# A change to a kernel

A Trainium2 kernel in raw Bass. Each change is traced through the code before it is run; then its result is given, and at the end why.

## The inputs

From the reference program:

~~~python
D_MODEL = 1024
BATCH = 1
SEQ = 256
DEPTH = 2
HEAD_DIM = 64
N_RET = 6
N_NSA = 6
N_KV = 2
HPG = N_NSA // N_KV
N_GM = 4
GM_DIM = 64
RET_W = N_RET * HEAD_DIM
NSA_W = N_NSA * HEAD_DIM
GM_W = N_GM * GM_DIM
MIX_W = RET_W + NSA_W + GM_W
RET_CHUNK = 128
CMP_LEN = 32
CMP_STRIDE = 16
SEL_BLOCK = 64
N_SEL = 16
WINDOW = 512
Q_BLOCK = 128
GM_CHUNK = 128
N_BUCKETS = 32
MAX_DISTANCE = 128
ROPE_THETA = 10000.0
D_FF = -(-8 * D_MODEL // (3 * 256)) * 256
SPLIT_SIZES = (RET_W, RET_W, RET_W, RET_W, NSA_W, 3 * 2 * N_KV * HEAD_DIM, 3 * N_NSA, 2 * GM_W)
IN_W = sum(SPLIT_SIZES)
EPS = 1e-6
BIG = 1e9
NEG = -1e30
N_EVEN = (DEPTH + 1) // 2
N_ODD = DEPTH // 2
HGRN_DIM = D_MODEL // 2
HGRN_HEAD_DIM = 128
HGRN_HEADS = HGRN_DIM // HGRN_HEAD_DIM
HGRN_CHUNK = 64
S5_DIM = D_MODEL - HGRN_DIM
S5_GROUP = 16
S5_GROUPS = S5_DIM // S5_GROUP
S5_STATE = 64
S5_DT_MIN = 1e-3
S5_DT_MAX = 1e-1
EVEN_IN = 4 * HGRN_DIM + S5_DIM
MLA_HEADS = 8
MLA_Q_RANK = 384
MLA_KV_RANK = 256
CONV_W = 3
def setup_inputs(seed=0):
    out = dict(first_inputs(seed))
    for name, value in second_inputs(seed + 1).items():
        if name != "x":
            out[name + "_2"] = value
    return out
def setup_inputs(seed=0):
    import zlib
    import numpy as np
    out = dict(_drawn_inputs(seed))
    spreads = {}
    factors = {'nsa_q_gain': 8.0,
     'nsa_k_gain': 8.0,
     'gm_b': 5.1,
     'norm_mix_g_2': 3.899,
     'norm_ffn_g_2': 3.883,
     'final_norm_g_2': 8.285,
     'hgrn_norm_g_2': 8.0,
     's5_a_re_2': 64.0,
     's5_a_im_2': 47.624,
     's5_log_dt_2': 50.2,
     's5_b_re_2': 64.0,
     's5_b_im_2': 64.0,
     's5_c_re_2': 64.0,
     's5_c_im_2': 64.0,
     's5_b_glu_2': 25.153,
     'mla_q_norm_g_2': 8.0,
     'mla_kv_norm_g_2': 8.0,
     'ffn_conv_b_2': 5.701}
    for name, (base, spread) in spreads.items():
        noise = np.random.default_rng([zlib.crc32(name.encode()), seed]).standard_normal(out[name].shape)
        drawn = base * np.exp(spread * noise) if base else spread * noise
        out[name] = __import__('jax').numpy.asarray(drawn.astype(out[name].dtype))
    for name, factor in factors.items():
        out[name] = (out[name] * factor).astype(out[name].dtype)
    return out
~~~

## The kernel

This version passes the check below. Parts that the changes do not touch are left out, as marked.

~~~python
from contextlib import ExitStack
import numpy as np
import concourse.bass as bass
from concourse import mybir
F32 = mybir.dt.float32
F32R = mybir.dt.float32r
I32 = mybir.dt.int32
ALU = mybir.AluOpType
ACT = mybir.ActivationFunctionType
AX_X = mybir.AxisListType.X
P = 128
T = 256
NT = T // P
D = 1024
KC = D // P
DEPTH = 2
HD = 64
NH = 6
HPG = 3
RET_W = NH * HD
IN_W = 3218
O_RQ, O_RK, O_RV, O_RG = 0, RET_W, 2 * RET_W, 3 * RET_W
O_NQ = 4 * RET_W
O_KV = O_NQ + RET_W
O_NG = O_KV + 768
O_GM = O_NG + 18
GM_W = 256
NCMP = 15
CMP_LEN, CMP_STRIDE = 32, 16
# ... lines 30 to 34 left out
COLS = 512
# ... lines 36 to 40 left out
HC = 64
# ... lines 42 to 53 left out
def shape_constants():
    f = np.float32
    p = np.arange(P)
    ident = np.eye(P, dtype=f)
# ... lines 58 to 69 left out
    decay = dec[:, :P, :].transpose(1, 0, 2).astype(f)
# ... lines 71 to 89 left out
        self.own, self.others = {}, {}
    def made(self, sem):
        self.own[sem.name] = self.own.get(sem.name, 0) + 1
        return self.own[sem.name]
    def next(self, sem, n=1):
        self.others[sem.name] = self.others.get(sem.name, 0) + n
        return self.others[sem.name]
# ... lines 97 to 99 left out
    def turn(self):
        return self.free[self.n % len(self.free)], self.n // len(self.free)
    def fill(self, name):
        self.at[name] = self.n
        self.n += 1
        return self.bank(name)
    def bank(self, name):
        return self.t[:, self.at[name] % len(self.full), :]
    def fills(self, name):
        return self.full[self.at[name] % len(self.full)], 1
    def filled(self, name):
        return self.full[self.at[name] % len(self.full)], self.at[name] // len(self.full) + 1
    def frees(self, name):
        return self.free[self.at[name] % len(self.free)], 1
    def freed(self, name):
        return self.free[self.at[name] % len(self.free)], self.at[name] // len(self.free) + 1
class Weights:
# ... lines 117 to 123 left out
    def load(self, name):
        slot = len(self.pieces) % len(self.landed)
        self.count[slot] += 16 * len(self.manifest[name][1])
        self.pieces.append([name, slot, self.count[slot], None])
        return self.landed[slot], self.count[slot]
    def plain(self):
        name, slot = self.pieces[-1][:2]
        return self.raw[:, slot, 0:self.size(name)]
    def release(self, sem, value):
        self.pieces[-1][3] = (sem, value)
# ... lines 134 to 152 left out
def build(nc, a, out):
    ctx = ExitStack()
    with ctx:
# ... lines 156 to 161 left out
        rows = sb("rows", [P, NT, D])
        hTh = sb("hTh", [P, KC, T], F32R)
        hTl = sb("hTl", [P, KC, T], F32R)
        NRAW, NPAIR, PIECE = 3, 3, 2048
        wraw = sb("wraw", [P, NRAW, PIECE])
        wpair = sb("wpair", [P, NPAIR, 2, PIECE], F32R)
        ident = sb("ident", [P, P])
# ... lines 169 to 182 left out
        ss = sb("ss", [P, 64])
        rs = sb("rs", [P, 64])
# ... lines 185 to 191 left out
        arena = sb("arena", [P, ARENA])
# ... lines 193 to 201 left out
        proj = c1("p (t n) -> p t n", NT * IN_W, t=NT)
        decay = c1("p (h n) -> p h n", NH * T, h=NH)
        bias = c1("p (h n) -> p h n", NH * 3 * P, h=NH)
        peT = c1("p (j k) -> p j k", 2 * DEPTH * CMP_LEN, rows=HD, j=2 * DEPTH)
        gains = c1("p (l k d) -> p l k d", DEPTH * 4 * HD, l=DEPTH, k=4)
        gmws = c1("p (l g n) -> p l g n", DEPTH * 4 * P, l=DEPTH, g=4)
        cw2 = c1("p (j n) -> p j n", DEPTH * 2 * HD, rows=HD, j=2 * DEPTH)
        qk = c1(None, 6 * T)
        qTr, kTr = (qk[:, k * 3 * T:(k + 1) * 3 * T].rearrange("p (b n) -> p b n", b=3) for k in range(2))
        probs = [qk[:, 0:512], qk[:, 512:1024], proj[:, 0, 0:512], proj[:, 1, 0:512]]
# ... lines 212 to 214 left out
        blocks = c1(None, 2 * CMP_LEN * 30)
        blk = blocks[0:HD].rearrange("p (j l n) -> p j l n", j=2, l=CMP_LEN)
        pcT = blocks[0:16, 0:NT * NH * P].rearrange("p (q n) -> p q n", q=NT * NH)
        onehot, line = blocks[0:NBUCKET + 1, 0:LINE], blocks[0:NH, LINE:2 * LINE]
        aT = proj[0:HD, :, 0:512].rearrange("p j (g n) -> p j g n", g=2)
        turned = c1(None, 1536)
        sT = turned.rearrange("p (b n) -> p b n", b=4)
        pT = turned.rearrange("p (b n) -> p b n", b=3)
        qn = c1("p (t n) -> p t n", NT * RET_W, t=NT)
        kn = c1("p (t n) -> p t n", NT * 256, t=NT)
        wsT = c1("p (g n) -> p g n", 4 * P, g=4)
        vn = c1("p (t n) -> p t n", NT * GM_W, t=NT)
        h1 = c1("p (j n) -> p j n", 2 * 30, rows=HD, j=2)
        kc = c1(None, 256, rows=16)
        kcn = c1(None, P, rows=16)
        s_c = c1("p (q n) -> p q n", NT * NH * NCMP, q=NT * NH)
# ... lines 231 to 241 stand in the diff
        sinT = c2("p (i n) -> p i n", ST * T, i=ST)
        eg = c2("p (t n) -> p t n", NT * 1024, t=NT)
        qTe = c2("p (h n) -> p h n", HG * T, h=HG)
        lf = c2("p (h n) -> p h n", HG * T, h=HG)
        key = c2("p (h n) -> p h n", HG * T, h=HG)
# ... lines 247 to 294 left out
        acc = Banks(accum, [sem(f"acc_full{i}") for i in range(4)], [sem(f"acc_free{i}") for i in range(4)])
        wk = Banks(work, [sem(f"work_full{i}") for i in range(4)], [sem(f"work_free{i}") for i in range(4)])
# ... lines 297 to 299 left out
        def panel(name, w, k, cols):
            c0, c1_ = cols
# ... lines 302 to 315 left out
        IN_COLS = [(c, min(c + COLS, IN_W)) for c in range(0, IN_W, COLS)]
# ... lines 317 to 357 left out
        S = {n: sem(n) for n in names}
        W = Weights(wraw, wpair, [sem(f"raw_in{i}") for i in range(NRAW)], S["w_low"], man)
# ... lines 360 to 363 left out
        def vec(at, n, src, slot=0):
# ... lines 365 to 397 left out
        def _(pe):
            ln, own = Counts(), S["pe_chain"]
            mm = nc.tensor.matmul
            tr = nc.tensor.transpose
# ... lines 402 to 421 left out
            def rows_by(name, width):
                b = []
                for t in range(NT):
                    pe.wait_ge(*acc.turn())
                    b.append(acc.fill(name + (t,)))
                per = min(KC, PIECE // width)
                for u in range(KC // per):
                    pe.wait_ge(*W.parts((name, u)))
                    w = [m.rearrange("p (c n) -> p c n", c=per) for m in W.pair()]
                    for t in range(NT):
                        for k in range(per):
                            c = u * per + k
                            i = mm3(b[t][:, 0:width], hT_at(c, slice(t * P, (t + 1) * P)), [m[:, k, :] for m in w], c == 0, c == KC - 1)
                        if u == KC // per - 1:
                            i.then_inc(*acc.fills(name + (t,)))
                    if u < KC // per - 1:
                        piece_used(i)
                    else:
                        W.used(*acc.filled(name + (NT - 1,)))
# ... lines 441 to 454 left out
            def ffn(n, tag):
# ... lines 456 to 460 left out
                def gate_up(f):
                    pe.wait_ge(*wk.turn())
                    b = wk.fill(("gu", tag, f))
                    pe.wait_ge(*W.parts(("gu", tag, f)))
# ... lines 465 to 470 left out
                def down(s):
                    pe.wait_ge(*W.parts(("dn", tag, s)))
                    w = [m.rearrange("p (c n) -> p c n", c=FSTEP) for m in W.pair()]
                    pe.wait_ge(S["hid_ready"], ln.next(S["hid_ready"], FSTEP))
                    for t in range(NT):
                        x_ = slice(t * P, (t + 1) * P)
# ... lines 477 to 483 left out
                    if s < NSTEP - 1:
                        i.then_inc(S["down_done"], 1)
                        W.used(S["down_done"], (NSTEP - 1) * tag + s + 1)
                    else:
                        W.used(*acc.filled(("y", tag, 3)))
# ... lines 489 to 497 left out
            for k, n in enumerate((NVEC, 88, 88)):
                pe.wait_ge(*wk.turn())
                b = wk.fill(("vec", k))
                tr(b[:, 0:n], vraw[0:n, k, :], ident[0:n, 0:n]).then_inc(*wk.fills(("vec", k)))
            pe.wait_ge(*wk.turn())
            b = wk.fill(("pe",))
            tr(b[0:HD, 0:P], peraw, ident[:]).then_inc(*wk.fills(("pe",)))
            pe.wait_ge(*wk.turn())
            b = wk.fill(("line",))
# ... lines 507 to 514 stand in the diff
                        pe.wait_ge(*wk.turn())
                        b = wk.fill(("rT", l, t, k))
                        for q in range(3):
# ... lines 518 to 523 stand in the diff
                    o.append(acc.fill(("ro", l, t)))
                def ret_out(h):
                    pe.wait_ge(*wk.freed(("rs", l, h)))
                    s = sT[:, h % 4, :]
                    e = slice(h * HD, (h + 1) * HD)
                    v = [proj[:, t, O_RV + h * HD:O_RV + (h + 1) * HD] for t in range(NT)]
                    i = mm(o[0][:, e], s[:, 0:P], v[0], start=True, stop=True)
                    if h == NH - 1:
                        i.then_inc(*acc.fills(("ro", l, 0)))
                    mm(o[1][:, e], s[:, P:2 * P], v[0], start=True, stop=False)
                    i = mm(o[1][:, e], s[:, 2 * P:3 * P], v[1], start=False, stop=True)
                    if h == NH - 1:
# ... lines 536 to 559 stand in the diff
                    b = wk.fill(("nqT", l, t))
                    for q in range(3):
                        i = tr(b[:, q * P:(q + 1) * P], qn[:, t, q * P:(q + 1) * P], ident[:])
                    i.then_inc(*wk.fills(("nqT", l, t)))
                pe.wait_ge(*wk.turn())
                b = wk.fill(("nkT", l))
                for br in range(2):
                    for t in range(NT):
                        i = tr(b[:, (br * NT + t) * P:(br * NT + t + 1) * P], kn[:, t, br * P:(br + 1) * P], ident[:])
                i.then_inc(*wk.fills(("nkT", l)))
                pe.wait_ge(*wk.turn())
                b = wk.fill(("wsT", l))
# ... lines 572 to 587 stand in the diff
                for j in range(2):
                    for g in range(2):
                        c = (j * 2 + g) * HD
                        i = mm(b[0:NCMP, c:c + HD], h1[:, j, g * NCMP:(g + 1) * NCMP], cw2[:, 2 * l + j, :], start=True, stop=True)
                i.then_inc(*wk.fills(("kc", l)))
# ... lines 593 to 595 left out
                for g in range(4):
                    i = mm(b[:, g * P:(g + 1) * P].rearrange("p (t n) -> p t n", t=NT), wsT[:, g, :],
                           vn[:, :, g * HD:(g + 1) * HD], start=True, stop=True)
# ... lines 599 to 602 left out
                tr(b[:, 0:NCMP], kcn[0:NCMP, :], ident[0:NCMP, 0:NCMP]).then_inc(*wk.fills(("kcT", l)))
                pe.wait_ge(*wk.freed(("nkT", l)))
                pe.wait_ge(*wk.freed(("kcT", l)))
                for g in range(2):
                    pe.wait_ge(*wk.turn())
                    b = wk.fill(("sc", l, g))
                    r = slice(HD * g, HD * g + HD)
                    for t in range(NT):
                        for q in range(HPG):
                            c = (t * HPG + q) * 16
                            i = mm(b[:, c:c + NCMP], qTn[r, q, t * P:(t + 1) * P], kTc[r, 0:NCMP], start=True, stop=True)
# ... lines 614 to 616 left out
                def score(n):
                    t, h = steps[n]
                    g, q = h // HPG, h % HPG
                    r = slice(HD * g, HD * g + HD)
# ... lines 621 to 695 left out
            for g in (1, 0, 2, 3, 4):
# ... lines 697 to 699 left out
                for q in range(2):
                    pe.wait_ge(*acc.turn())
                    b = acc.fill(("even", g, q))
                    pe.wait_ge(*W.parts((("even", g), q)))
# ... lines 704 to 738 left out
            for n in range(NCH):
# ... lines 740 to 742 left out
                for h in range(HG):
                    dst = o[t][po:po + HC, h * P:(h + 1) * P]
# ... lines 745 to 856 left out
            for n in range(len(steps) + LAG + 1):
                if n < len(steps):
# ... lines 859 to 864 left out
                    mm(b[:, 0:K], qrT[r, h // 2, t * P:(t + 1) * P], krT[r, 0:K], start=False, stop=True).then_inc(*wk.fills(("ms", n)))
# ... lines 866 to 894 left out
        def _(act):
            ln, own = Counts(), S["act_chain"]
            fn = nc.scalar.activation
            def norm():
                for t in range(NT):
                    act.wait_ge(S["x_ready"], ln.next(S["x_ready"]))
                    fn(rows[:, t, :], x[:, t, :], ACT.Square, accum_out=ss[:, t:t + 1]).then_inc(S["norm_sums"], 1)
            highs = [0]
            def split_high(n):
                for k in range(highs[0], min(highs[0] + n, len(W.split))):
                    act.wait_ge(*W.loaded(k))
                    if k >= NPAIR:
                        act.wait_ge(*W.emptied(k))
                    fn(W.pair(k)[0], W.source(k), ACT.Copy).then_inc(S["w_high"], 1)
                    highs[0] = k + 1
            def hT_high(n, t, q):
                act.wait_ge(*wk.freed(("T", n, t, q)))
                fn(hTh[:, 4 * q:4 * q + 4, t * P:(t + 1) * P], stage[:, q, :].rearrange("p (k n) -> p k n", k=4), ACT.Copy).then_inc(S["hT_high"], 1)
# ... lines 913 to 917 left out
            def mixed_high(l):
                for t in range(NT):
                    for q in range(2):
                        act.wait_ge(*wk.filled(("T", ("mixed", l), t, q)))
                        b = wk.bank(("T", ("mixed", l), t, q)).rearrange("p (k n) -> p k n", k=4)
                        fn(hTh[:, 4 * q:4 * q + 4, t * P:(t + 1) * P], b, ACT.Copy).then_inc(S["hT_high"], 1)
# ... lines 924 to 938 left out
            def ffn(n, tag):
                normed_high(n)
                v = vecs[:, tag - 1, :] if tag >= 2 else None
                for s in range(NSTEP):
# ... lines 943 to 946 left out
                    for f in chunks:
# ... lines 948 to 951 left out
                        if tag < 2:
                            fn(sg[:, f % 4, :], b[:, 0:T], ACT.Silu).then_inc(S["act_silu"], 1)
                        else:
                            fn(sg[:, f % 4, :], b[:, 0:T], ACT.Identity, scale=v[:, 44 + f:45 + f], bias=v[:, 66 + f:67 + f]).then_inc(S["conv_in"], 1)
                    if tag >= 2:
                        for f in chunks:
                            act.wait_ge(S["conv_done"], ln.next(S["conv_done"]))
                            fn(sg[:, f % 4, :], sg[:, f % 4, :], ACT.Silu).then_inc(S["act_silu"], 1)
                    split_high(1)
                    for f in chunks:
# ... lines 962 to 964 left out
                        fn(hidh[:, f % 4, :], sg[:, f % 4, :], ACT.Copy).then_inc(S["hid_high"], 1)
                    if s:
                        split_high(1)
            act.dma_start(ident[:], a["const_ident"]).then_inc(S["ident_in"], 16)
            for dst, src in P1:
                act.dma_start(dst, src, allow_slow_non_contiguous=True).then_inc(S["params_in"], 16)
            for dst, src in TABLES:
                act.dma_start(dst, src, allow_slow_non_contiguous=True).then_inc(S["tables_in"], 16)
# ... lines 973 to 976 left out
            fn(line, b[0:NH, :], ACT.Copy).then_inc(*wk.frees(("line",)))
# ... lines 978 to 982 left out
            for l in range(DEPTH):
# ... lines 984 to 986 left out
                if l == 0:
                    act.wait_ge(S["line_out"], 16)
                    for h in range(NH):
                        act.dma_start(bias[:, h, :], bass.AP(bias_line, h * P * LINE + P - 1, [[LINE - 1, P], [1, 3 * P]])).then_inc(S["bias_in"], 16)
                for g, (c0, c1_) in enumerate(IN_COLS):
                    if g < 5:
                        split_high(1)
                    for t in range(NT):
                        act.wait_ge(*acc.filled(("in", l, g, t)))
                        b = acc.bank(("in", l, g, t))
# ... lines 997 to 1017 stand in the diff
                    fn(qTn[:, :, t * P:(t + 1) * P], b[:, 0:384].rearrange("p (b n) -> p b n", b=3), ACT.Copy).then_inc(*wk.frees(("nqT", l, t)))
# ... lines 1019 to 1028 stand in the diff
                def exps(n):
                    t, h = n // NH, n % NH
                    K = P * (t + 1)
                    act.wait_ge(S["scores_ready"], ln.next(S["scores_ready"]))
                    for br in range(2):
# ... lines 1034 to 1036 left out
                def probsT(n):
# ... lines 1038 to 1046 left out
                    fn(pT[:, n % 3, 0:w], b[:, 0:w], ACT.Copy).then_inc(*wk.frees(("pT", l, n)))
                for n in range(NT * NH + LAG):
                    if n < NT * NH:
                        exps(n)
                    if n == 0:
                        for k in range(3):
                            act.wait_ge(*wk.filled(("pcT", l, k)))
                            b = wk.bank(("pcT", l, k))
                            fn(pcT[0:NCMP, 4 * k:4 * k + 4, :], b[0:NCMP, :].rearrange("p (q n) -> p q n", q=4), ACT.Copy).then_inc(*wk.frees(("pcT", l, k)))
# ... lines 1056 to 1061 left out
                if l == DEPTH - 1:
                    act.wait_ge(S["mixed"], ln.next(S["mixed"], DEPTH))
                    for dst, src in P2:
                        act.dma_start(dst, src, allow_slow_non_contiguous=True).then_inc(S["s5_params_in"], 16)
# ... lines 1066 to 1069 left out
            for g in (1, 0, 2, 3, 4):
                if g < 4:
                    split_high(1)
                for q in range(2):
# ... lines 1074 to 1077 left out
                    elif g in (0, 4):
                        dst = qTe if g == 0 else uT
                        fn(dst[:, 2 * q:2 * q + 2, :].rearrange("p h n -> p (h n)"), b, ACT.Copy).then_inc(*acc.frees(("even", g, q)))
                    else:
                        fn(eg[:, q, (g - 2) * 512:(g - 1) * 512], b, ACT.Copy).then_inc(*acc.frees(("even", g, q)))
# ... lines 1083 to 1096 left out
            for t in range(NT):
                act.wait_ge(*wk.filled(("kkT", t)))
                b = wk.bank(("kkT", t))
                fn(kk[:, t].rearrange("p h n -> p (h n)"), b, ACT.Copy).then_inc(*wk.frees(("kkT", t)))
            act.wait_ge(*acc.freed(("even", 3, 1)))
            fn(eg[:, :, 512:1024], eg[:, :, 512:1024], ACT.Silu).then_inc(S["silu_ready"], 1)
            act.wait_ge(S["silu_ready"], ln.made(S["silu_ready"]))
            for t in range(NT):
                act.wait_ge(*wk.freed(("eT", t)))
                fn(hTh[:, 0:4, t * P:(t + 1) * P], stage[:, t, :].rearrange("p (k n) -> p k n", k=4), ACT.Copy).then_inc(S["hT_high"], 1)
            for q in range(4):
                act.wait_ge(*acc.freed(("sy", q)))
                fn(zT[:, q, :], uT[:, q, :], ACT.Gelu_apprx_tanh).then_inc(S["s5_z"], 1)
# ... lines 1110 to 1123 left out
            for q in range(2):
                act.wait_ge(S["z_gated"], ln.next(S["z_gated"]))
                fn(hTh[:, 4 + 2 * q:6 + 2 * q, :], zT[:, 2 * q:2 * q + 2, :], ACT.Copy, scale=0.5).then_inc(S["hT_high"], 1)
# ... lines 1127 to 1139 left out
            for g, (c0, c1_) in enumerate(ODD_COLS):
                for t in range(NT):
                    act.wait_ge(*acc.filled(("odd", g, t)))
                    b = acc.bank(("odd", g, t))
                    fn(oin[:, t, c0:c1_], b[:, 0:c1_ - c0], ACT.Copy).then_inc(*acc.frees(("odd", g, t)))
            for q in range(4):
                act.wait_ge(*acc.filled(("qn", q)))
                b = acc.bank(("qn", q))
                fn(qnT[:, 2 * q:2 * q + 2, :].rearrange("p h n -> p (h n)"), b, ACT.Copy).then_inc(*acc.frees(("qn", q)))
                act.wait_ge(*acc.filled(("qr", q)))
                b = acc.bank(("qr", q))
                fn(qr[:, :, q * P:(q + 1) * P], b[:, 0:T].rearrange("p (t n) -> p t n", t=NT), ACT.Copy).then_inc(*acc.frees(("qr", q)))
            for g in range(2):
                for q in range(2 * g, 2 * g + 2):
                    act.wait_ge(*acc.filled(("kn", q)))
                    b = acc.bank(("kn", q))
                    fn(knT[:, 2 * q:2 * q + 2, :].rearrange("p h n -> p (h n)"), b, ACT.Copy).then_inc(*acc.frees(("kn", q)))
                for t in range(NT):
                    act.wait_ge(*acc.filled(("v", t, g)))
                    b = acc.bank(("v", t, g))
                    fn(vt[:, t, g * 512:(g + 1) * 512], b, ACT.Copy).then_inc(*acc.frees(("v", t, g)))
            for t in range(NT):
                act.wait_ge(*wk.filled(("qrT", t)))
                b = wk.bank(("qrT", t))
                fn(qrT[:, :, t * P:(t + 1) * P], b.rearrange("p (b n) -> p b n", b=4), ACT.Copy).then_inc(*wk.frees(("qrT", t)))
# ... lines 1165 to 1194 left out
        def _(pool):
# ... lines 1196 to 1217 left out
            def s5_tables():
# ... lines 1219 to 1280 left out
                for r, (f1, f2, op) in enumerate(((cr, ci, ALU.subtract), (ci, cr, ALU.add))):
# ... lines 1282 to 1285 left out
                    for g in range(2):
                        p_ = slice(64 * g, 64 * g + 64)
                        to = S["s5_pad"] if r and g else own
# ... lines 1289 to 1295 left out
                while n < T:
# ... lines 1297 to 1307 left out
                    to = S["table_done"] if 2 * n == T else own
# ... lines 1309 to 1350 left out
        def _(dve):
# ... lines 1352 to 1354 left out
            def over(ap, n):
                return ap.unsqueeze(len(ap.shape)).to_broadcast(list(ap.shape) + [n])
# ... lines 1357 to 1360 left out
            def split_low(n):
                for k in range(lows[0], min(lows[0] + n, len(W.split))):
                    dve.wait_ge(S["w_high"], k + 1)
                    hi, lo = W.pair(k)
                    tt(lo, W.source(k), hi, ALU.subtract).then_inc(S["w_low"], 1)
                    lows[0] = k + 1
            def into_hT(n, gain):
# ... lines 1368 to 1371 left out
                for t in range(NT):
                    for q in range(2):
# ... lines 1374 to 1378 left out
                        tt(stage[:, q, :].rearrange("p (k n) -> p k n", k=4), b, over(vecs[:, 0, gain + 4 * q:gain + 4 * q + 4], P), ALU.mult).then_inc(*wk.frees(("T", n, t, q)))
# ... lines 1380 to 1444 left out
            def combine(l, t):
# ... lines 1446 to 1450 left out
                dst = rows[:, t, RET_W:2 * RET_W].rearrange("p (h d) -> p h d", d=HD)
                for br in range(3):
# ... lines 1453 to 1455 left out
                    tt(o, b, over(gate[:, t, :, br], HD), ALU.mult).then_inc(*acc.frees(("no", l, t, br)))
                    dve.wait_ge(*acc.freed(("no", l, t, br)))
                    if br:
                        to = S["mixed"] if t and br == 2 else own
                        tt(dst, dst, o, ALU.add).then_inc(to, 1)
                        dve.wait_ge(to, ln.made(to))
            dve.wait_ge(S["x_in"], 16)
            dve.sem_inc(S["x_ready"], NT)
            for k, n in enumerate((NVEC, 88, 88)):
# ... lines 1465 to 1470 left out
            v.tensor_copy(peT[:].rearrange("p j k -> p (j k)"), b[0:HD, 0:P]).then_inc(*wk.frees(("pe",)))
# ... lines 1472 to 1485 left out
            dve.wait_ge(own, ln.made(own))
            ts(lbt[:, 12:16], lbt[:, 8:12], -0.5, 0.5, ALU.mult, ALU.add).then_inc(own, 1)
            dve.wait_ge(own, ln.made(own))
            tt(lbt[:, 8:12], lbt[:, 8:12], lbt[:, 12:16], ALU.add).then_inc(own, 1)
            dve.wait_ge(own, ln.made(own))
# ... lines 1491 to 1503 stand in the diff
                sq = nsq.rearrange("p (t n) -> p t n", t=NT)
                tt(sq, q3, q3, ALU.mult).then_inc(own, 1)
                dve.wait_ge(own, ln.made(own))
                ssv = ss[:, 4:24].rearrange("p (t n) -> p t n", t=NT)
                v.tensor_reduce(ss[:, 4:16].rearrange("p (t h) -> p t h", t=NT), sq.rearrange("p t (h d) -> p t h d", d=HD), AX_X, ALU.add).then_inc(own, 1)
                dve.wait_ge(own, ln.made(own))
                sk4 = sk.rearrange("p (t b n) -> p t b n", t=NT, b=2)
                for t in range(NT):
# ... lines 1512 to 1517 stand in the diff
                    qv = qn[:, t, :].rearrange("p (q g d) -> p g q d", q=HPG, g=2)
                    src = proj[:, t, O_NQ:O_KV].rearrange("p (g q d) -> p g q d", q=HPG, g=2)
                    tt(qv, src, over(rs[:, 4 + t * NH:4 + (t + 1) * NH].rearrange("p (g q) -> p g q", g=2), HD), ALU.mult).then_inc(own, 1)
                    dve.wait_ge(own, ln.made(own))
                    stt(qn[:, t, :].rearrange("p (h d) -> p h d", d=HD), qn[:, t, :].rearrange("p (h d) -> p h d", d=HD), HD ** -0.5,
                                across(gains[:, l, 0, :], 1, NH), ALU.mult, ALU.mult).then_inc(own, 1)
                    dve.wait_ge(own, ln.made(own))
                    kv_ = kn[:, t, :].rearrange("p (b g d) -> p b g d", b=2, g=2)
                    tt(kv_, k4[:, t].rearrange("p b (g d) -> p b g d", g=2),
                               over(rs[:, 16 + 4 * t:20 + 4 * t].rearrange("p (b g) -> p b g", b=2), HD), ALU.mult).then_inc(own, 1)
                    dve.wait_ge(own, ln.made(own))
# ... lines 1529 to 1555 stand in the diff
                               over(rs[:, 24 + 4 * t:28 + 4 * t], HD), ALU.mult).then_inc(own, 1)
                    dve.wait_ge(own, ln.made(own))
                dve.wait_ge(*wk.filled(("wsT", l)))
                b = wk.bank(("wsT", l)).rearrange("p (g n) -> p g n", g=4)
# ... lines 1560 to 1575 stand in the diff
                dve.wait_ge(*wk.freed(("kc", l)))
                tt(kcn[0:NCMP, :], kc[0:NCMP, 0:P], kc[0:NCMP, 0:P], ALU.mult).then_inc(own, 1)
                dve.wait_ge(own, ln.made(own))
                v.tensor_reduce(ss[0:NCMP, 32:34], kcn[0:NCMP, :].rearrange("p (g d) -> p g d", g=2), AX_X, ALU.add).then_inc(S["head_sums"], 1)
                dve.wait_ge(S["head_sums"], ln.made(S["head_sums"]))
                dve.wait_ge(S["head_scale"], ln.next(S["head_scale"], 2))
                kc3 = kcn[0:NCMP, :].rearrange("p (g d) -> p g d", g=2)
                tt(kc3, kc[0:NCMP, 0:P].rearrange("p (g d) -> p g d", g=2), over(rs[0:NCMP, 32:34], HD), ALU.mult).then_inc(own, 1)
                dve.wait_ge(own, ln.made(own))
                tt(kc3, kc3, across(gains[0:NCMP, l, 1, :], 1, 2), ALU.mult).then_inc(S["kc_rows"], 1)
# ... lines 1586 to 1588 left out
                v.tensor_copy(kTc[:, 0:NCMP], b[:, 0:NCMP]).then_inc(*wk.frees(("kcT", l)))
                if l == 0:
                    dve.wait_ge(S["bias_in"], 16 * NH)
                for g in range(2):
                    dve.wait_ge(*wk.filled(("sc", l, g)))
                    b = wk.bank(("sc", l, g))[:, 0:NT * HPG * 16].rearrange("p (q n) -> p q n", n=16)
                    for t in range(NT):
                        at = (1 - t) * P + CMP_LEN - 1
                        i = tt(s_c[:, t * NH + g * HPG:t * NH + (g + 1) * HPG], b[:, t * HPG:(t + 1) * HPG, 0:NCMP],
                               bias[:, g * HPG:(g + 1) * HPG, at:at + 14 * CMP_STRIDE + 1:CMP_STRIDE], ALU.add)
# ... lines 1599 to 1604 left out
                v.tensor_reduce(nmax[:, 8:20], s_c, AX_X, ALU.max).then_inc(own, 1)
                dve.wait_ge(own, ln.made(own))
                tt(s_c, s_c, over(nmax[:, 8:20], NCMP), ALU.subtract).then_inc(S["cmp_scores"], 1)
                dve.wait_ge(S["cmp_scores"], ln.made(S["cmp_scores"]))
                dve.wait_ge(S["cmp_exp"], ln.next(S["cmp_exp"]))
                v.tensor_reduce(lsum[:, :, :, 0], s_c, AX_X, ALU.add).then_inc(own, 1)
# ... lines 1611 to 1614 left out
                for n in range(NT * NH):
# ... lines 1616 to 1624 left out
                    v.tensor_reduce(nmax[:, 2 * (n % 4):2 * (n % 4) + 2], s, AX_X, ALU.max, negate=True).then_inc(S["scores_ready"], 1)
                    if n == 1:
                        dve.wait_ge(*acc.filled(("gm", l)))
                        g_ = acc.bank(("gm", l)).rearrange("p (g t n) -> p g t n", g=4, t=NT)
                        for g in range(4):
                            dst = rows[:, :, 2 * RET_W + g * HD:2 * RET_W + (g + 1) * HD]
# ... lines 1631 to 1637 left out
                    if n == 2:
                        dve.wait_ge(S["silu_ready"], ln.next(S["silu_ready"]))
                        for t_ in range(NT):
                            r3 = ro[:, t_, :].rearrange("p (h d) -> p h d", d=HD)
                            tt(r3, r3, over(rs[:, 36 + NH * t_:36 + NH * (t_ + 1)], HD), ALU.mult).then_inc(own, 1)
                            dve.wait_ge(own, ln.made(own))
                        tt(ro, ro, proj[:, :, O_RG:O_NQ], ALU.mult).then_inc(own, 1)
                        dve.wait_ge(own, ln.made(own))
                    if n == 3:
                        dve.wait_ge(S["gates_ready"], ln.next(S["gates_ready"]))
# ... lines 1648 to 1658 left out
            for r in range(2):
                for key_, dst in (("bbT", bbT), ("cT", cT)):
# ... lines 1661 to 1665 left out
                    v.tensor_copy(dst[:, r].rearrange("p i n -> p (i n)"), b).then_inc(*wk.frees((key_, r)))
# ... lines 1667 to 1689 left out
            tt(chunks(lf), over(chunks(bcum)[:, :, HC - 1], HC), chunks(bcum), ALU.subtract).then_inc(S["hg_cum"], 1)
# ... lines 1691 to 1735 left out
            v.tensor_reduce(ss[:, 4:12], kk.rearrange("p t h n -> p (t h) n"), AX_X, ALU.add).then_inc(S["head_sums"], 1)
# ... lines 1737 to 1821 left out
            v.tensor_reduce(ss[:, 4:6], osq[:, :, 0:MQ], AX_X, ALU.add).then_inc(S["head_sums"], 1)
            dve.wait_ge(S["head_sums"], ln.made(S["head_sums"]))
            v.tensor_reduce(ss[:, 6:8], osq[:, :, MQ:MQ + MKV], AX_X, ALU.add).then_inc(S["head_sums"], 1)
# ... lines 1825 to 1832 left out
            for t in range(NT):
                ts(oin[:, t, 0:MQ], oin[:, t, 0:MQ], rs[:, 4 + t:5 + t], None, ALU.mult).then_inc(own, 1)
                dve.wait_ge(own, ln.made(own))
                to = S["odd_rows"] if t else own
# ... lines 1837 to 1925 left out
~~~

## The check

Each version is built for the chip and then run in the instruction-level simulator with its race detector on. The run must end, and the outputs must be finite and agree with the reference within bounds. A version can fail by a data race, a semaphore race, a deadlock, NaN or inf, wrong values, a read of memory that it has not written, or a refusal by the build. The simulator fills memory that was never written with NaN and refuses most reads of bytes that still belong to an earlier tile. The race detector takes semaphore waits and drains, with what follows from them, as order. Queue order serves between TensorE's matmuls and transposes, except in the row-tile case below; on another engine it does not order a compute instruction's write after an earlier compute instruction's read, whatever the distance. It also counts as data races, when nothing orders them, two engines on one PSUM bank and 32-partition quadrant, reads included; two matmuls from different row tiles of one tiling mode into one bank and quadrant; and two Pool instructions in which different Q7 cores both read or both write the same 16 partitions, the cores being counted from each operand's start partition. A wait on an engine's compute instruction covers its earlier compute instructions. Most reads of SBUF or PSUM bytes last written under another tensor's name are refused, padding included.

## Change 1, to the kernel above

~~~diff
--- before.py
+++ after.py
@@ -231,11 +231,12 @@
         nmax = c1(None, 32)
         lsum = c1("p (t h b) -> p t h b", 36, t=NT, h=NH)
         gate = c1("p (t h b) -> p t h b", 36, t=NT, h=NH)
-        rsq = osum = qn
+        osum = qn
+        rsq = rows[:, :, RET_W:2 * RET_W]
         free_rows = rows[:].rearrange("p t n -> p (t n)")
         rtmp = [free_rows[:, 0:768], free_rows[:, 768:1536], qk[:, 0:768], qk[:, 768:1536]]
-        nsq = free_rows[:, 0:768]
-        sk = free_rows[:, 1536:2048]
+        nsq = qn.rearrange("p t n -> p (t n)")
+        sk = vn.rearrange("p t n -> p (t n)")
         vraw = qn.rearrange("p t n -> p (t n)")[:, 0:3 * P].rearrange("p (k n) -> p k n", k=3)
         c2 = Carve()
         cosT = c2("p (i n) -> p i n", ST * T, i=ST)
@@ -507,8 +508,16 @@
             mm(b[0:NH, :], relb[:], onehot, start=True, stop=True).then_inc(*wk.fills(("line",)))
             for l in range(DEPTH):
                 hT_of(("mix", l))
-                for g, (c0, c1_) in enumerate(IN_COLS):
-                    rows_by(("in", l, g), c1_ - c0)
+                def in_panel(g):
+                    rows_by(("in", l, g), IN_COLS[g][1] - IN_COLS[g][0])
+                def ret_score(h):
+                    pe.wait_ge(*wk.turn())
+                    b = wk.fill(("rs", l, h))
+                    r = slice(HD * (h % 2), HD * (h % 2) + HD)
+                    mm(b[:, 0:T], kTr[r, h // 2, 0:P], qTr[r, h // 2, :], start=True, stop=True)
+                    mm(b[:, T:T + P], kTr[r, h // 2, P:T], qTr[r, h // 2, P:T], start=True, stop=True).then_inc(*wk.fills(("rs", l, h)))
+                for g in range(3):
+                    in_panel(g)
                 pe.wait_ge(S["rotated"], ln.next(S["rotated"]))
                 for t in range(NT):
                     for k, off in enumerate((O_RQ, O_RK)):
@@ -518,6 +527,18 @@
                             i = tr(b[:, q * P:(q + 1) * P], proj[:, t, off + q * P:off + (q + 1) * P], ident[:])
                         i.then_inc(*wk.fills(("rT", l, t, k)))
                 pe.wait_ge(*wk.freed(("rT", l, NT - 1, 1)))
+                in_panel(3)
+                for h in range(3):
+                    ret_score(h)
+                in_panel(4)
+                for j in range(2):
+                    pe.wait_ge(*wk.turn())
+                    b = wk.fill(("aT", l, j))
+                    for g in range(2):
+                        for t in range(NT):
+                            c = O_KV + j * P + g * HD
+                            i = tr(b[0:HD, (g * NT + t) * P:(g * NT + t + 1) * P], proj[:, t, c:c + HD], ident[:])
+                    i.then_inc(*wk.fills(("aT", l, j)))
                 o = []
                 for t in range(NT):
                     pe.wait_ge(*acc.turn())
@@ -536,24 +557,23 @@
                         i.then_inc(*acc.fills(("ro", l, 1)))
                     else:
                         i.then_inc(S["ret_mixed"], 1)
-                for h in range(NH):
-                    pe.wait_ge(*wk.turn())
-                    b = wk.fill(("rs", l, h))
-                    r = slice(HD * (h % 2), HD * (h % 2) + HD)
-                    mm(b[:, 0:T], kTr[r, h // 2, 0:P], qTr[r, h // 2, :], start=True, stop=True)
-                    mm(b[:, T:T + P], kTr[r, h // 2, P:T], qTr[r, h // 2, P:T], start=True, stop=True).then_inc(*wk.fills(("rs", l, h)))
-                    if h >= 2:
-                        ret_out(h - 2)
-                ret_out(NH - 2)
-                ret_out(NH - 1)
+                for h in range(3):
+                    ret_out(h)
+                    ret_score(3 + h)
+                in_panel(5)
+                for h in range(3, NH):
+                    ret_out(h)
+                in_panel(6)
+                pe.wait_ge(S["blocks_ready"], ln.next(S["blocks_ready"]))
+                pe.wait_ge(*wk.turn())
+                b = wk.fill(("h1", l))
                 for j in range(2):
-                    pe.wait_ge(*wk.turn())
-                    b = wk.fill(("aT", l, j))
-                    for g in range(2):
-                        for t in range(NT):
-                            c = O_KV + j * P + g * HD
-                            i = tr(b[0:HD, (g * NT + t) * P:(g * NT + t + 1) * P], proj[:, t, c:c + HD], ident[:])
-                    i.then_inc(*wk.fills(("aT", l, j)))
+                    pe.wait_ge(*W.load(("w1", l, j)))
+                    w1 = W.plain()[0:HD].rearrange("p (l h) -> p l h", l=CMP_LEN)
+                    for k in range(CMP_LEN):
+                        i = mm(b[0:HD, j * 32:j * 32 + 30], w1[:, k, :], blk[:, j, k, :], start=(k == 0), stop=(k == CMP_LEN - 1))
+                    W.release(*wk.filled(("h1", l)))
+                i.then_inc(*wk.fills(("h1", l)))
                 pe.wait_ge(S["nsa_rows"], ln.next(S["nsa_rows"]))
                 for t in range(NT):
                     pe.wait_ge(*wk.turn())
@@ -572,16 +592,6 @@
                 for g in range(4):
                     i = tr(b[:, g * P:(g + 1) * P], gmws[:, l, g, :], ident[:])
                 i.then_inc(*wk.fills(("wsT", l)))
-                pe.wait_ge(S["blocks_ready"], ln.next(S["blocks_ready"]))
-                pe.wait_ge(*wk.turn())
-                b = wk.fill(("h1", l))
-                for j in range(2):
-                    pe.wait_ge(*W.load(("w1", l, j)))
-                    w1 = W.plain()[0:HD].rearrange("p (l h) -> p l h", l=CMP_LEN)
-                    for k in range(CMP_LEN):
-                        i = mm(b[0:HD, j * 32:j * 32 + 30], w1[:, k, :], blk[:, j, k, :], start=(k == 0), stop=(k == CMP_LEN - 1))
-                    W.release(*wk.filled(("h1", l)))
-                i.then_inc(*wk.fills(("h1", l)))
                 pe.wait_ge(*wk.freed(("h1", l)))
                 pe.wait_ge(*wk.turn())
                 b = wk.fill(("kc", l))
@@ -997,21 +1007,31 @@
                         fn(proj[:, t, c0:c1_], b[:, 0:c1_ - c0], ACT.Copy).then_inc(*acc.frees(("in", l, g, t)))
                     if g < 5:
                         split_high(1)
+                    if g == 2:
+                        act.wait_ge(*acc.freed(("in", l, 2, NT - 1)))
+                        fn(proj[:, :, O_RG:O_NQ], proj[:, :, O_RG:O_NQ], ACT.Silu).then_inc(S["silu_ready"], 1)
+                        for t in range(NT):
+                            for k, dst in enumerate((qTr, kTr)):
+                                act.wait_ge(*wk.filled(("rT", l, t, k)))
+                                b = wk.bank(("rT", l, t, k))
+                                fn(dst[:, :, t * P:(t + 1) * P], b[:, 0:384].rearrange("p (b n) -> p b n", b=3), ACT.Copy).then_inc(*wk.frees(("rT", l, t, k)))
+                    if g == 4:
+                        for j in range(2):
+                            act.wait_ge(*wk.filled(("aT", l, j)))
+                            b = wk.bank(("aT", l, j))
+                            fn(aT[:, j].rearrange("p g n -> p (g n)"), b[0:HD, :], ACT.Copy).then_inc(*wk.frees(("aT", l, j)))
+                    if g == 5:
+                        for t in range(NT):
+                            act.wait_ge(*acc.filled(("ro", l, t)))
+                            b = acc.bank(("ro", l, t))
+                            fn(rows[:, t, 0:RET_W], b[:, 0:RET_W], ACT.Copy).then_inc(*acc.frees(("ro", l, t)))
                 split_high(1)
-                for t in range(NT):
-                    for k, dst in enumerate((qTr, kTr)):
-                        act.wait_ge(*wk.filled(("rT", l, t, k)))
-                        b = wk.bank(("rT", l, t, k))
-                        fn(dst[:, :, t * P:(t + 1) * P], b[:, 0:384].rearrange("p (b n) -> p b n", b=3), ACT.Copy).then_inc(*wk.frees(("rT", l, t, k)))
                 act.wait_ge(*acc.freed(("in", l, 6, NT - 1)))
                 fn(proj[:, :, O_GM:IN_W], proj[:, :, O_GM:IN_W], ACT.Gelu_apprx_tanh).then_inc(S["gelu_ready"], 1)
-                act.wait_ge(S["gelu_ready"], ln.made(S["gelu_ready"]))
+                act.wait_ge(*wk.filled(("h1", l)))
+                b = wk.bank(("h1", l))
+                fn(h1, b[0:HD, 0:64].rearrange("p (j n) -> p j n", j=2)[:, :, 0:30], ACT.Gelu_apprx_tanh).then_inc(*wk.frees(("h1", l)))
                 fn(gate.rearrange("p t h b -> p t (h b)"), proj[:, :, O_NG:O_GM], ACT.Tanh, scale=0.5).then_inc(S["gates_ready"], 1)
-                act.wait_ge(S["gates_ready"], ln.made(S["gates_ready"]))
-                for j in range(2):
-                    act.wait_ge(*wk.filled(("aT", l, j)))
-                    b = wk.bank(("aT", l, j))
-                    fn(aT[:, j].rearrange("p g n -> p (g n)"), b[0:HD, :], ACT.Copy).then_inc(*wk.frees(("aT", l, j)))
                 for t in range(NT):
                     act.wait_ge(*wk.filled(("nqT", l, t)))
                     b = wk.bank(("nqT", l, t))
@@ -1019,10 +1039,6 @@
                 act.wait_ge(*wk.filled(("nkT", l)))
                 b = wk.bank(("nkT", l))
                 fn(kTn.rearrange("p b n -> p (b n)"), b, ACT.Copy).then_inc(*wk.frees(("nkT", l)))
-                act.wait_ge(*wk.filled(("h1", l)))
-                b = wk.bank(("h1", l))
-                fn(h1, b[0:HD, 0:64].rearrange("p (j n) -> p j n", j=2)[:, :, 0:30], ACT.Gelu_apprx_tanh).then_inc(*wk.frees(("h1", l)))
-                fn(proj[:, :, O_RG:O_NQ], proj[:, :, O_RG:O_NQ], ACT.Silu).then_inc(S["silu_ready"], 1)
                 act.wait_ge(S["cmp_scores"], ln.next(S["cmp_scores"]))
                 fn(s_c, s_c, ACT.Exp).then_inc(S["cmp_exp"], 1)
                 act.wait_ge(S["cmp_exp"], ln.made(S["cmp_exp"]))
@@ -1491,13 +1507,33 @@
             split_low(NPAIR - 1)
             for l in range(DEPTH):
                 into_hT(("mix", l), V_ATTN + KC * l)
-                split_low(5)
+                split_low(4)
+                def decay_scores(heads_):
+                    for h in heads_:
+                        dve.wait_ge(*wk.filled(("rs", l, h)))
+                        b = wk.bank(("rs", l, h))
+                        if h >= 4:
+                            dve.wait_ge(S["ret_mixed"], (NH - 1) * l + h - 3)
+                        tt(sT[:, h % 4, 0:T], b[:, 0:T], decay[:, h, :], ALU.mult)
+                        tt(sT[:, h % 4, T:T + P], b[:, T:T + P], decay[:, h, 0:P], ALU.mult).then_inc(*wk.frees(("rs", l, h)))
                 if l == 0:
                     dve.wait_ge(S["tables_in"], 16 * len(TABLES))
                 dve.wait_ge(*acc.freed(("in", l, 1, NT - 1)))
                 rotate(proj[:, :, 0:2 * RET_W].rearrange("p t (h d) -> p t h d", d=HD), rope[:, :, 0, :], rope[:, :, 1, :], 2 * NH, rtmp)
                 dve.sem_inc(S["rotated"], 1)
-                split_low(6)
+                split_low(4)
+                decay_scores(range(3))
+                split_low(2)
+                decay_scores(range(3, NH))
+                dve.wait_ge(*wk.freed(("aT", l, 1)))
+                for j in range(2):
+                    for g in range(2):
+                        src = aT[:, j, g, :]
+                        win = bass.AP(src.tensor, src.offset, [list(src.ap[0]), [1, CMP_LEN], [CMP_STRIDE, NCMP]])
+                        to = S["blocks_ready"] if j and g else own
+                        tt(blk[:, j, :, g * NCMP:(g + 1) * NCMP], win, over(peT[:, 2 * l + j, :], NCMP), ALU.add).then_inc(to, 1)
+                        dve.wait_ge(to, ln.made(to))
+                split_low(1)
                 dve.wait_ge(*acc.freed(("in", l, 5, NT - 1)))
                 q3 = proj[:, :, O_NQ:O_KV]
                 k4 = proj[:, :, O_KV + 256:O_KV + 768].rearrange("p t (b n) -> p t b n", b=2)[:, :, :, 0:P]
@@ -1512,6 +1548,12 @@
                     tt(sk4[:, t], k4[:, t], k4[:, t], ALU.mult).then_inc(own, 1)
                     dve.wait_ge(own, ln.made(own))
                 v.tensor_reduce(ss[:, 16:24], sk.rearrange("p (q d) -> p q d", d=HD), AX_X, ALU.add).then_inc(S["head_sums"], 1)
+                dve.wait_ge(S["head_sums"], ln.made(S["head_sums"]))
+                dve.wait_ge(S["gelu_ready"], ln.next(S["gelu_ready"]))
+                zv = proj[:, :, O_GM + GM_W:IN_W]
+                tt(vn, zv, zv, ALU.mult).then_inc(own, 1)
+                dve.wait_ge(own, ln.made(own))
+                v.tensor_reduce(ss[:, 24:32].rearrange("p (t h) -> p t h", t=NT), vn.rearrange("p t (h d) -> p t h d", d=HD), AX_X, ALU.add).then_inc(S["head_sums"], 1)
                 dve.wait_ge(S["head_sums"], ln.made(S["head_sums"]))
                 dve.wait_ge(S["head_scale"], ln.next(S["head_scale"]))
                 for t in range(NT):
@@ -1529,27 +1571,12 @@
                     to = S["nsa_rows"] if t else own
                     tt(kv_, kv_, across(gains[:, l, 2:4, :], 2, 2), ALU.mult).then_inc(to, 1)
                     dve.wait_ge(to, ln.made(to))
-                for h in range(NH):
-                    dve.wait_ge(*wk.filled(("rs", l, h)))
-                    b = wk.bank(("rs", l, h))
-                    if h >= 4:
-                        dve.wait_ge(S["ret_mixed"], (NH - 1) * l + h - 3)
-                    tt(sT[:, h % 4, 0:T], b[:, 0:T], decay[:, h, :], ALU.mult)
-                    tt(sT[:, h % 4, T:T + P], b[:, T:T + P], decay[:, h, 0:P], ALU.mult).then_inc(*wk.frees(("rs", l, h)))
-                dve.wait_ge(S["gelu_ready"], ln.next(S["gelu_ready"]))
-                zv = proj[:, :, O_GM + GM_W:IN_W]
-                tt(vn, zv, zv, ALU.mult).then_inc(own, 1)
+                dve.wait_ge(*acc.freed(("ro", l, NT - 1)))
+                ro = rows[:, :, 0:RET_W]
+                tt(rsq, ro, ro, ALU.mult).then_inc(own, 1)
                 dve.wait_ge(own, ln.made(own))
-                v.tensor_reduce(ss[:, 24:32].rearrange("p (t h) -> p t h", t=NT), vn.rearrange("p t (h d) -> p t h d", d=HD), AX_X, ALU.add).then_inc(S["head_sums"], 1)
+                v.tensor_reduce(ss[:, 36:48].rearrange("p (t h) -> p t h", t=NT), rsq.rearrange("p t (h d) -> p t h d", d=HD), AX_X, ALU.add).then_inc(S["head_sums"], 1)
                 dve.wait_ge(S["head_sums"], ln.made(S["head_sums"]))
-                dve.wait_ge(*wk.freed(("aT", l, 1)))
-                for j in range(2):
-                    for g in range(2):
-                        src = aT[:, j, g, :]
-                        win = bass.AP(src.tensor, src.offset, [list(src.ap[0]), [1, CMP_LEN], [CMP_STRIDE, NCMP]])
-                        to = S["blocks_ready"] if j and g else own
-                        tt(blk[:, j, :, g * NCMP:(g + 1) * NCMP], win, over(peT[:, 2 * l + j, :], NCMP), ALU.add).then_inc(to, 1)
-                        dve.wait_ge(to, ln.made(to))
                 dve.wait_ge(S["head_scale"], ln.next(S["head_scale"]))
                 for t in range(NT):
                     tt(vn[:, t, :].rearrange("p (h d) -> p h d", d=HD), zv[:, t, :].rearrange("p (h d) -> p h d", d=HD),
@@ -1560,16 +1587,6 @@
                 tt(wsT, b, across(triu[:], 1, 4), ALU.mult).then_inc(*wk.frees(("wsT", l)))
                 dve.wait_ge(*wk.freed(("wsT", l)))
                 dve.sem_inc(S["gm_rows"], 1)
-                for t in range(NT):
-                    dve.wait_ge(*acc.filled(("ro", l, t)))
-                    b = acc.bank(("ro", l, t))
-                    v.tensor_copy(rows[:, t, 0:RET_W], b[:, 0:RET_W]).then_inc(*acc.frees(("ro", l, t)))
-                    dve.wait_ge(*acc.freed(("ro", l, t)))
-                ro = rows[:, :, 0:RET_W]
-                tt(rsq, ro, ro, ALU.mult).then_inc(own, 1)
-                dve.wait_ge(own, ln.made(own))
-                v.tensor_reduce(ss[:, 36:48].rearrange("p (t h) -> p t h", t=NT), rsq.rearrange("p t (h d) -> p t h d", d=HD), AX_X, ALU.add).then_inc(S["head_sums"], 1)
-                dve.wait_ge(S["head_sums"], ln.made(S["head_sums"]))
                 dve.wait_ge(*wk.filled(("kc", l)))
                 b = wk.bank(("kc", l))
                 v.tensor_copy(kc[0:NCMP, :], b[0:NCMP, 0:256]).then_inc(*wk.frees(("kc", l)))
~~~

### Trace

1. Hunks, in the diff's order.
 - Carve aliases: `rsq` becomes `rows[:, :, 384:768]`, `nsq` becomes flat `qn` (2·384 = 768 columns), `sk` becomes flat `vn` (2·256 = 512 columns).
 - PE, panels: `in_panel` and `ret_score` are defined. Panels 0 to 2 come before `rotated`, panel 3 after the `rT` transposes, then three scores, panel 4, and the `aT` transposes of `proj` into work banks.
 - PE, retention: outputs and scores interleave, panels 5 and 6 follow, and the `h1` matmuls move before the `nsa_rows` wait.
 - PE: the old `h1` block is removed.
 - ACT: the g loop gains silu plus `rT` copies at g=2, `aT` copies at g=4 and `ro` copies at g=5. `h1` moves up, and two self waits go.
 - ACT: the old `h1` and silu are removed.
 - DVE: splits become 4+4+2+1, with `decay_scores` and the `blk` windows moved up. The `vn` sums move before the first `head_scale` wait. `ro` is now waited for, not copied.

2. Aliases. `nsq` is written, reduced and waited for on `own` before `qn` is written again. `sk` is read by the reduce into `ss[:, 16:24]`. The next `tt(vn, zv, zv, ...)` follows `dve.wait_ge(S["head_sums"], ln.made(...))`, which closes that overwrite. `rsq` columns 384:768 lie beside `ro` columns 0:384 and do not overlap them.

3. Silu at g=2. `IN_COLS[2]` is (1024, 1536), and `O_RG:O_NQ` is 1152:1536, wholly inside it. ACT first waits on `acc.freed(("in", l, 2, NT - 1))`. The source is complete, and no later panel copy touches those columns.

4. Work banks per layer. The fills are rT00, rT01, rT10, rT11, rs0, rs1, rs2, aT0, aT1, rs3, rs4, rs5. With four banks each turn waits for the fill four back.
 - aT0 waits for rT11, freed by ACT.
 - aT1 waits for rs0, freed by DVE.
 - rs3 waits for rs1, rs4 for rs2, rs5 for aT0.
 Could rs5 wait for ever? ACT frees aT0 at g=4, before it asks for panel 5. No cycle there.

5. Accumulator banks. Panels 0 to 4 take fills 0 to 9, ro 10 and 11, panel 5 12 and 13, panel 6 14 and 15 (relative to the layer's start). Panel 5 waits for panel 4's frees. Panel 6 waits for the ro frees, which ACT gives at g=5 after panel 5's copies. PE finishes `ret_out(5)` before panel 6. `decay_scores` at h=4 needs `ret_mixed` at 5l+1, which `ret_out(0)` gives earlier on PE. No deadlock shows.

6. Weight pieces. Panels 0 to 5 use two pieces each (per = 4), and panel 6 is 146 wide and uses one: 13 in all. With the one at the end of `into_hT`, DVE splits 2+1+4+4+2+1 = 14, the same total as 2+1+5+6. Before the first `decay_scores` eleven pieces are split for l=0 (k = 0 to 10), one more than panels 0 to 4 consume.

7. The `aT` transposes on PE. They read `proj[:, t, c:c + HD]` with `c = O_KV + j * P + g * HD`. `O_KV` is 1920, so j=0 reads 1920:2048 and j=1 reads 2048:2176. Panel 3 covers 1536:2048 and panel 4 covers 2048:2560. ACT is the writer: `fn(proj[:, t, c0:c1_], b[:, 0:c1_ - c0], ACT.Copy).then_inc(*acc.frees(("in", l, g, t)))`.
 What orders the j=1 reads after ACT's g=4 copies? After `in_panel(4)` the printed code has only `pe.wait_ge(*wk.turn())`, `wk.fill` and the transposes. No wait on `acc.freed(("in", l, 4, NT - 1))` appears.

8. Could an indirect wait supply that order?
 - Panel 4's own acc turns wait for the frees of panel 2, four fills back.
 - Its `W.parts` waits reach piece 9. ACT cannot put that piece's high half behind its g=4 copies, since those copies wait for panel 4 to be filled. The wait can cover earlier copies at most.
 - aT0's turn is an rT copy, issued in ACT's g=2 step, before the g=4 copies.
 - aT1's turn is rs0's free. DVE gives it after the rotation, eleven low splits and the filled rs0. None of these waits for a panel 4 copy.
 - `rotated` depends on panel 1's copies.
 Every path ends before ACT's g=4 copies.

9. The timing by hand, l=0. PE's last panel 4 matmul for t=1 increments `acc.fills(("in", 0, 4, 1))`. ACT may then start `proj[:, 1, 2048:2560]`. PE meanwhile runs four transposes for j=0 and enters j=1, reading `proj[:, 1, 2048:2112]` with nothing between. The Trainium skill's architecture page states that engines run in parallel and synchronise only through semaphores, so the queue position of the copy protects nothing. ACT's wait on `wk.filled(("aT", l, j))` orders its later overwrite of `aT`, not its earlier panel copy. The removed arrangement put `aT` after all seven panels and after the ro and score turns; the moved block brought no replacement wait. This is an unordered read and write of the same SBUF bytes, in both layers.

10. Remaining places.
 - `aT` lies on `proj[0:64, :, 0:512]`. ACT writes it after the aT fill, which follows the rT reads on PE. Retention values at 768:1152 stay clear.
 - `blk` shares `blocks` with `line`. DVE waits for the aT free, and ACT reached that after `S["line_out"]` at l=0.
 - `h1` on PE waits for `blocks_ready`, and ACT waits for `wk.filled(("h1", l))`.
 - The removed gelu and gate self waits guarded disjoint columns: gelu works on `O_GM:IN_W`, tanh on `O_NG:O_GM`.
 - DVE's ro square waits for `acc.freed(("ro", l, NT - 1))`, which covers both ACT copies.
 - The `head_sums` order remains nsa, gm, ro. Its partner's lines are left out.

11. Weighing. The unordered access at j=1 exists on every schedule, because no semaphore path links panel 4's copies to the transposes. Stale or unwritten values could follow from it, but the race detector judges order directly and should report it first. The expected result is a data race between ACT's panel 4 copy into `proj` and PE's `aT` transposes.

Verdict before the run: it fails with a data race (chance of passing: 4 in 100).

### Result

The version failed with a data race.

~~~text
RaceCondition: Single-core race (core 0)
READ(arena) without proper synchronization with prior op WRITE(arena) which is Activation instruction #72, but this READ is only synchronized with Activation instructions through #71.
Prior Instruction I-8899 : ACT Activation wait:S[acc_full2]>=2 out=[dt.float32@arena_set+1536:[[21888, 128], [1, 512]]] in=[dt.float32@accum_set+1024:[[2048, 128], [1, 512]], 0, 1, 0] func=ActivationFunctionType.Copy  update:S[acc_free2]++1
Current Instruction I-376 :  PE Matmult wait:S[work_free0]>=4 out=[dt.float32@work_set:[[2048, 64], [1, 128]]] in=[dt.float32@ident_set:[[128, 128], [1, 128]], dt.float32@arena_set+1920:[[21888, 128], [1, 64]]] start_tensor_calc=True stop_tensor_calc=True is_transpose=True tile_size=(128, 64) tile_position=(0, 0) 
~~~

## Trying a fix

Steps 7 to 9 found the missing wait. The message shows its j=0 face: Activation #72 writes 1536:2048 of `proj`, panel 3 for t=0, while PE's transpose at +1920 is ordered only through #71. One wait on panel 4's last free covers both panels and both j.

~~~diff
--- before.py
+++ after.py
@@ -532,4 +532,5 @@
                     ret_score(h)
                 in_panel(4)
+                pe.wait_ge(*acc.freed(("in", l, 4, NT - 1)))
                 for j in range(2):
                     pe.wait_ge(*wk.turn())
~~~

The free of panel 4, t=1, comes from ACT's copy, and a wait on it covers ACT's earlier copies, panel 3 included. PE has already issued all panel 4 matmuls, and ACT needs no later PE work before those copies, so no cycle shows. The wait adds no increment and no space. What remains is a second fault hidden so far, likely in a left-out count or in Pool's part of `head_sums`; the printed waits suggest none. Chance of passing: 85 in 100.

The patched version passed the check.

The run confirms that the one added wait ends the reported race and that no further fault shows in the check; the patched version was not run on a chip. It cures the fault, since PE now starts the `aT` transposes after ACT's copies. It gives up the overlap of the j=0 transposes with panel 4's copies, which they do not read. Every moved block stays, and the printed code shows no other place to mend.

## Why change 1 failed

The check's rule decides: semaphore waits give order between engines, and a wait on an engine's compute instruction covers its earlier compute instructions. The Trainium skill's architecture page agrees that engines run in parallel unless a semaphore orders them. Before the change, `ro` took fills 14 and 15, so its turns waited for panel 5's frees, which lie behind panels 3 and 4 on ACT. A chip could transpose stale `proj` bytes.

The trace in hindsight. The verdict was right, and steps 7 and 8 decided it. The pair, however, was named one panel late. Step 11 is false in "The expected result is a data race between ACT's panel 4 copy into `proj` and PE's `aT` transposes": the reported write is panel 3's, read with j=0. Step 7 had computed that read but asked only about j=1, although step 8 places aT0's turn in ACT's g=2 step, before panel 3's copies too. Panel 4's copy against j=1, described in step 9, follows from the code but no message shows it; the wait in the patched version orders both. Step 10 left the `head_sums` partner open on omitted lines, and the passing run shows no fault there.

To carry over. When PE reads of an SBUF region filled by another engine's evacuation copies are moved earlier, find for each column range read, the first included, a wait that reaches the last copy into it. A bank turn proves only that the fill four back was freed, with the freeing engine's compute instructions before that and what it had waited for by then.
